# A change to a kernel

A Trainium2 kernel in Tile. Each change is traced through the code before it is run; then its result is given, and at the end why.

## The inputs

From the reference program:

~~~python
D_MODEL = 1024
BATCH = 1
SEQ = 256
DEPTH = 2
N_EVEN = (DEPTH + 1) // 2
N_ODD = DEPTH // 2
POOL_WINDOWS = (2, 4, 8, 16)
POOL_GROUPS = 4
POOL_WIDTH = D_MODEL // 2
POOL_GDIM = POOL_WIDTH // POOL_GROUPS
SGU_GROUPS = 4
SGU_WIDTH = D_MODEL // 2
SGU_GDIM = SGU_WIDTH // SGU_GROUPS
SGU_CHUNK = 128
EVEN_IN = POOL_WIDTH + 2 * SGU_WIDTH
EVEN_MIX = POOL_WIDTH + SGU_WIDTH
NSA_HEADS = 8
NSA_KV_GROUPS = 2
NSA_HPG = NSA_HEADS // NSA_KV_GROUPS
NSA_HEAD_DIM = 64
NSA_WIDTH = NSA_HEADS * NSA_HEAD_DIM
NSA_KV_WIDTH = NSA_KV_GROUPS * NSA_HEAD_DIM
CMP_BLOCK = 32
CMP_STRIDE = 16
CMP_HIDDEN = 128
SEL_BLOCK = 64
SEL_TOPK = 16
WINDOW = 512
Q_BLOCK = 128
FORCE_SCORE = 1.0e4
ROPE_THETA = 500000.0
ROPE_DIM = NSA_HEAD_DIM // 4
RET_HEADS = 4
RET_HEAD_DIM = 128
RET_WIDTH = RET_HEADS * RET_HEAD_DIM
RET_CHUNK = 128
RET_THETA = 10000.0
ODD_IN = NSA_WIDTH + 6 * NSA_KV_WIDTH + 3 * NSA_HEADS + 4 * RET_WIDTH
ODD_MIX = NSA_WIDTH + RET_WIDTH
NEG_INF = -1.0e30
N_MOD = 9
def setup_inputs(seed=0):
    out = dict(first_inputs(seed))
    for name, value in second_inputs(seed + 1).items():
        if name != "x":
            out[name + "_2"] = value
    return out
def setup_inputs(seed=0):
    import zlib
    import numpy as np
    out = dict(_drawn_inputs(seed))
    spreads = {}
    factors = {'ev_sgu_ln_g': 2.706,
     'ev_sgu_ln_b': 6.956,
     'od_cmp_k_pos': 8.0,
     'norm_g_2': 4.208,
     'da_subln_2': 8.0,
     'ga_q_norm_2': 8.0,
     'ga_k_norm_2': 8.0}
    for name, (base, spread) in spreads.items():
        noise = np.random.default_rng([zlib.crc32(name.encode()), seed]).standard_normal(out[name].shape)
        drawn = base * np.exp(spread * noise) if base else spread * noise
        out[name] = __import__('jax').numpy.asarray(drawn.astype(out[name].dtype))
    for name, factor in factors.items():
        out[name] = (out[name] * factor).astype(out[name].dtype)
    return out
~~~

## The kernel

This version passes the check below. Parts that the changes do not touch are left out, as marked.

~~~python
import math
from contextlib import contextmanager
import numpy as np
import concourse.bass as bass
import concourse.tile as tile
from concourse import mybir
F32 = mybir.dt.float32
F32R = mybir.dt.float32r
I32 = mybir.dt.int32
AF = mybir.ActivationFunctionType
ALU = mybir.AluOpType
AX = mybir.AxisListType
PSUM = bass.MemoryType.PSUM
P = 128
D = 1024
KD = D // P
T = 256
F = 2816
NF = F // P
# ... lines 20 to 44 stand in the diff
        nc, wp = self.nc, self.wp
        raw = wp.tile([P, 1024], F32, name="raw", tag="raw", bufs=RAW)
        nc.sync.dma_start(raw, src)
        hi = wp.tile([P, 1024], F32R, name="whi", tag="hi", bufs=RING)
        lo = wp.tile([P, 1024], F32R, name="wlo", tag="lo", bufs=RING)
        nc.scalar.copy(hi, raw)
        nc.vector.tensor_sub(lo, raw, hi.bitcast(F32))
        return (hi.rearrange("p (a b) -> p a b", a=a), lo.rearrange("p (a b) -> p a b", a=a))
    def mm3(self, out, lh, ll, rh, rl, first, last):
        mm = self.nc.tensor.matmul
        mm(out, lh, rh, start=first, stop=False)
        mm(out, lh, rl, start=False, stop=False)
        mm(out, ll, rh, start=False, stop=last)
# ... lines 58 to 64 left out
        nc.vector.tensor_scalar(m, ss, scale, eps, op0=ALU.mult, op1=ALU.add)
# ... lines 66 to 68 left out
    def square_sum(self, x, weight=1.0):
# ... lines 70 to 80 left out
    def residual(self, y, tt, g, eps, weight=1.0):
        nc = self.nc
        x = self.x[tt]
        ss = self.square_sum(y, weight)
        yg = []
        for n in range(2):
            t = self.t("bt", name="yg")
            nc.vector.tensor_tensor(t, y[n], g[:, n * 512:n * 512 + 512], op=ALU.mult)
            yg.append(t)
        r = self.power(ss, eps / weight ** 2)
        for n in range(2):
            h = slice(n * 512, n * 512 + 512)
            nc.vector.scalar_tensor_tensor(x[:, h], yg[n], r, x[:, h], op0=ALU.mult, op1=ALU.add)
    def rms(self, tt):
        nc = self.nc
# ... lines 96 to 148 stand in the diff
        res = []
        for k in range(KD):
            ps = self.t(tag, name="tps")[:, :n]
            for tt in range(ntt):
                nc.tensor.transpose(ps[:, tt * P:tt * P + P], src(tt, k), self.ident)
            t = self.t(out, dt=F32R, name="yhl")
            hi, lo = t[:, :n], t[:, n:]
            nc.scalar.copy(hi, ps)
            nc.vector.tensor_sub(lo, ps, hi.bitcast(F32))
            res.append((hi, lo))
        return res
# ... lines 160 to 162 left out
        nc.scalar.activation(t, g, AF.Tanh, scale=0.5)
# ... lines 164 to 168 left out
    def parts(self, tag, h, n):
        nc = self.nc
        hh = self.t(tag, dt=F32R, name="hh")[:, :n]
        nc.scalar.copy(hh, h)
# ... lines 173 to 179 stand in the diff
            hh, hl = parts
            for tt in tts:
                for n in range(2):
# ... lines 183 to 223 stand in the diff
                w = self.weight(down(0, f // 2), 2)
# ... lines 225 to 249 stand in the diff
    def project_steps(self, xt, tts, w, n, ps, tail=0):
        wts = []
        def part(kp, i, kk):
            k = 2 * kp + kk
            s = slice(tts[i] * P, tts[i] * P + P)
            wt = wts[kp]
            self.mm3(ps[i][:, :n], xt[k][0][:, s], xt[k][1][:, s], wt[0][:, kk, :n], wt[1][:, kk, :n], k == 0, k == KD - 1)
        m, q = len(tts), KD // 2
        for kp in range(q - tail):
# ... lines 259 to 263 left out
        for kp in range(q - tail, q):
# ... lines 265 to 271 left out
    def project_streams(self, xt, w, ps):
        wts = [None] * 4
        for s in range(2):
            banks = ps(s)
            for kp in range(KD // 2):
                if s == 0:
                    wts[kp] = self.weight(w(kp), 2)
                for kk in range(2):
                    k = 2 * kp + kk
                    for i in range(2):
                        c = slice((2 * s + i) * P, (2 * s + i) * P + P)
# ... lines 283 to 292 stand in the diff
        for tt in range(4):
            self.x.append(cp.tile([P, D], F32, name=f"x{tt}"))
        for tt in range(2):
            nc.sync.dma_start(self.x[tt], a["x"][tt])
        self.ident = cp.tile([P, P], F32, name="ident")
# ... lines 298 to 304 left out
    def col(self, base):
        return lambda k: self.cols[:, base + k:base + k + 1]
# ... lines 307 to 323 left out
        for tt in range(2):
# ... lines 325 to 337 left out
    def ada_setup(self):
        nc, cp = self.nc, self.cp
# ... lines 340 to 346 stand in the diff
        self.ada_done = 0
    def ada(self, n):
        nc = self.nc
        for _ in range(n):
# ... lines 351 to 365 left out
    def modulation(self, l, k, s):
        assert self.ada_done >= (l * 9 + k + 2) * KD
        return (lambda kk: self.mcol[:, l, k + 1, s, kk:kk + 1], lambda kk: self.mcol[:, l, k, s, kk:kk + 1])
    def gates(self, l, k, streams, tag):
        nc = self.nc
        assert self.ada_done >= (l * 9 + k + 3) * KD
        b = C_NORMG + (l * 6 + 2 * (k // 3) + 1) * 8
        out = []
# ... lines 374 to 380 stand in the diff
                                        gc[:, 4 * h:4 * h + 4].unsqueeze(2).to_broadcast([P, 4, P]), op=ALU.mult)
                ps = self.t(tag, name="gps")
                nc.tensor.matmul(ps, self.ones, d.rearrange("p a b -> p (a b)"), start=True, stop=True)
                nc.scalar.copy(g[:, h * 512:h * 512 + 512], ps)
            out.append(g)
        return out
    def gelu2(self, out, x, n):
# ... lines 388 to 392 left out
        nc.scalar.activation(s, s, AF.Tanh, scale=math.sqrt(2 / math.pi))
# ... lines 394 to 404 stand in the diff
        for tt in range(2):
            v = self.t("av", name="v")
            self.gelu2(v, pv[tt], 512)
            bs = self.st(6)
# ... lines 409 to 427 left out
        sb = self.t("cst", (1, 512), name="sgu_b")
        nc.sync.dma_start(sb, a["sgu_b"])
        av = []
        for tt in range(2):
            t = self.t("av", name="a")
            nc.scalar.copy(t, pa[tt])
            av.append(t)
# ... lines 435 to 441 stand in the diff
            d = self.t("df", (P, T), name="diff")
# ... lines 443 to 449 stand in the diff
            nc.scalar.activation(t[:, :T], ps2, AF.Copy, scale=sc)
            nc.vector.scalar_tensor_tensor(t[:, T:], ps2, sc, t[:, :T].bitcast(F32), op0=ALU.mult, op1=ALU.subtract)
# ... lines 452 to 458 stand in the diff
            u = self.t("u", (P, T))
            self.gelu2(u, ps, T)
            ut.append(u)
            d = pool(c)
            if c:
                yt.append(pool_out(c - 1, last))
            last = d
# ... lines 466 to 472 stand in the diff
                nc.tensor.matmul(o, self.ones[:1], sb[:, gs], start=False, stop=True)
            y = self.t("df", (P, T), name="yb")
# ... lines 475 to 478 left out
            yt.append((t[:, :T], t[:, T:]))
# ... lines 480 to 487 stand in the diff
        x1, x2 = xv[:, :, :half], xv[:, :, half:2 * half]
# ... lines 489 to 496 left out
        nc.vector.tensor_tensor(x1, x1, t[1], op=ALU.subtract)
# ... lines 498 to 507 stand in the diff
                t = self.t("L", name="z" + name)[:, :n]
                nc.scalar.activation(t, ps[tt][:, :n], AF.Copy, scale=scale)
                z[name].append(t)
        def chunk(*args):
# ... lines 512 to 518 stand in the diff
        mask = self.t("msk", (P, T), name="mask")
# ... lines 520 to 529 left out
        for tt in range(2):
# ... lines 531 to 533 left out
        for tt in range(2):
            self.rope_half(z["q"][tt], 8, 64, 8, 64, tt)
        chunk(2, "wg", 280)
        for tt in range(2):
# ... lines 538 to 541 left out
        kt = [[self.t("L", (P, 2, T), name="kt") for _ in range(2)] for _ in range(2)]
# ... lines 543 to 547 left out
        qt = []
# ... lines 549 to 562 left out
        def compress(i):
# ... lines 564 to 576 left out
            blk = self.t("A", (P, 16, 2, 15), name="blk")
            for g in range(2):
                base = src[g]
# ... lines 580 to 593 stand in the diff
                    nc.scalar.activation(kct[r, par].rearrange("p g n -> p (g n)"), ps[r], AF.Copy, scale=0.5)
            else:
                for g in range(2):
# ... lines 597 to 603 stand in the diff
        def ret_steps():
# ... lines 605 to 620 left out
        for _ in range(2):
# ... lines 622 to 628 left out
        yc = [self.t("L", name="yc") for _ in range(2)]
        state = {}
        def scores_cmp(t):
# ... lines 632 to 648 left out
            pc = self.t("A", (P, 8, 32), name="pc")
            nc.gpsimd.memset(pc, 0.0)
            nc.vector.tensor_tensor(pc[:, :, :15], scp, cf.unsqueeze(2).to_broadcast([P, 8, 15]), op=ALU.mult)
# ... lines 652 to 658 stand in the diff
            nc.scalar.copy(pct, ps)
            state["pct", t] = pct
            state["o", t] = self.t("o", (P, 8, 64))
        def scores(t, h):
            nk = t + 1
            ts = slice(t * P, t * P + P)
            gate = z["wg"][t][:, 256:280].rearrange("p (h c) -> p h c", c=3)
# ... lines 666 to 679 left out
            state[t, h] = pt
# ... lines 681 to 687 stand in the diff
            pT = self.t("A", (P, 2, T), name="pT")
            if h % 2:
                nc.vector.tensor_copy(pT[:, :, :nk * P], tps[:, :, :nk * P])
# ... lines 691 to 711 left out
        for _ in ret:
# ... lines 713 to 716 left out
        yd = [self.t("L", name="yd") for _ in range(2)]
        sr = []
        for h in range(4):
# ... lines 720 to 726 left out
            s = self.t("A", name="rs")[:, :384]
            dc = decay[h // 2][:, h % 2]
            nc.vector.tensor_tensor(s[:, :T], ps[:, :T], dc, op=ALU.mult)
# ... lines 730 to 736 stand in the diff
                s = sr[h]
                if tt == 0:
                    nc.tensor.matmul(po[:, h], s[:, :P], z["rv"][0][:, hs], start=True, stop=True)
# ... lines 740 to 742 left out
            for h in range(4):
                bs = self.st(6)
                nc.vector.bn_stats(bs, po[:, h])
                nc.vector.bn_aggr(mv[:, 2 * h:2 * h + 2], bs)
            r = self.rstd(mv.rearrange("p (h c) -> p c h", c=2)[:, 1], 4, 1.0, 1e-5)
# ... lines 748 to 756 stand in the diff
        nc.tensor.matmul(ps, q, k, start=True, stop=True)
        nm, s = self.st(1), self.st(1)
        nc.vector.tensor_reduce(nm, ps, axis=AX.X, op=ALU.max, negate=True)
        p = self.t("A", name="p")[:, :nk]
        nc.scalar.activation(p, ps, AF.Exp, bias=nm, accum_out=s)
        return p, s
# ... lines 763 to 769 stand in the diff
        nc.scalar.copy(pT[:, :n], tps[:, :n])
        for j, kt in enumerate(kts):
            nc.tensor.matmul(o, pT[:, j], v(kt), start=j == 0, stop=j == n - 1)
    def da_mixer(self):
# ... lines 774 to 787 stand in the diff
# ... lines 788 to 791 left out
        nlam = self.t("nlam", (P, 1))
        nc.vector.tensor_tensor(nlam, le[:, 1:2], le[:, 0:1], op=ALU.subtract)
        nc.vector.tensor_single_scalar(nlam, nlam, 0.2, op=ALU.subtract)
        sub = self.t("sub", (P, 1))
        nc.sync.dma_start(sub, a["subln"])
# ... lines 797 to 803 stand in the diff
            z = self.t("rz", (P, T), name="z")
            zs = self.t("rz", (P, T), name="zs")
            scale = 0.125 if which == 0 else 1.0
# ... lines 807 to 823 left out
        po, s0s, probs, ys, yt = {}, {}, {}, {}, []
        def keys(qt):
            return (0, 1, 2, 3) if qt < 2 else (2, 3)
        def att_scores(h, qt):
# ... lines 828 to 834 left out
            nc.vector.scalar_tensor_tensor(c1, c1, s0, nlam, op0=ALU.mult, op1=ALU.mult)
            nc.vector.tensor_copy(s0s[h][:, qt:qt + 1], s0)
            nc.vector.scalar_tensor_tensor(p0, p1, c1, p0, op0=ALU.mult, op1=ALU.add)
# ... lines 838 to 852 stand in the diff
# ... lines 853 to 857 left out
# ... lines 858 to 864 stand in the diff
            nc.scalar.activation(hi, ps, AF.Copy, scale=sub)
            nc.vector.scalar_tensor_tensor(lo, ps, sub, hi.bitcast(F32), op0=ALU.mult, op1=ALU.subtract)
            yt.append((hi, lo))
# ... lines 868 to 870 left out
        for n in range(len(seq) + 1):
# ... lines 872 to 876 left out
            if n >= 1:
                h, qt = seq[n - 1]
                att_values(h, qt)
                if qt == 3:
                    finish(h)
# ... lines 882 to 890 stand in the diff
        sv = src.rearrange("p (h w) -> p h w", w=w)
# ... lines 892 to 894 left out
        sb = cs[:, 1].rearrange("p (m two) -> p m two", two=2)
# ... lines 896 to 902 left out
    def ga_mixer(self):
        nc, a = self.nc, self.a
        cs = self.t("cs", (P, 2, 2, P))
# ... lines 906 to 912 stand in the diff
            nc.scalar.copy(z, ps)
            zv = z.rearrange("p (h d) -> p h d", d=P)
            sq = self.t("z", name="sq")[:, :w]
# ... lines 916 to 926 left out
# ... lines 927 to 933 stand in the diff
                v.append(t)
            src = [heads(ps[i][:, :T], 2, 2 * s + i, 1) for i in range(2)]
# ... lines 936 to 952 stand in the diff
                nc.vector.tensor_copy(t, tp)
                qT.append(t)
            yield
        for _ in query_steps(0):
# ... lines 957 to 959 left out
        po, sm, probs = {}, {}, {}
        def att_scores(hb, hh, qt):
            probs[hb, hh, qt], s = self.scores(qT[hb * 4 + hh][:, qt * P:qt * P + P], kt[hb], 512)
            if hh == 0:
                sm[hb, qt] = self.st(4)
# ... lines 965 to 971 stand in the diff
        seq = [(hb, hh, qt) for hb in range(2) for qt in range(2) for hh in range(4)]
        for n in range(len(seq) + 1):
            if n < len(seq):
                att_scores(*seq[n])
            if n < 6:
# ... lines 977 to 986 stand in the diff
            for tt in range(out.shape[0]):
                self.nc.sync.dma_start(out[tt], self.x[tt])
            return True
# ... lines 990 to 1022 stand in the diff
            for i in range(2):
                k = 6 * i
                n = 1 if l == 1 and i == 1 else 2
                if n == 2:
# ... lines 1027 to 1053 stand in the diff
    Program(tc, a, stop).run()
# ... lines 1055 to 1092 left out
        lo = np.maximum(t + 1 - w, 0)
# ... lines 1094 to 1106 left out
    tt = np.arange(T).reshape(2, P).T[:, :, None]
# ... lines 1108 to 1119 left out
    qk = w[:, :2048].reshape(D, 16, P)[:, :, perm].reshape(D, 2048)
# ... lines 1121 to 1152 left out
~~~

## The check

Each version is built for the chip and then run in the instruction-level simulator with its race detector on. The run must end, and the outputs must be finite and agree with the reference within bounds. A version can fail by a data race, a semaphore race, a deadlock, NaN or inf, wrong values, a read of memory that it has not written, or a refusal by the build. The simulator fills memory that was never written with NaN and refuses most reads of bytes that still belong to an earlier tile. Tile gives a tile its slot at its first write; tiles of one tag take their slots in the order in which the code first writes them, while other ready work may be reordered; a deadlock over slots is found when the kernel is built.

## Change 1, to the kernel above

~~~diff
--- before.py
+++ after.py
@@ -20,25 +20,30 @@
 EPS = 1e-6
 BIG = 1.0e30
 RAW, RING, TAIL = 3, 5, 3
+BANKS = {"t": 2, "p": 2, "S": 3, "o": 1}
+SHARED = {"xt": 16, "full": 2, "xs": 3}
 NCOL = 32 + 4 + 144 + 96
 C_MIXPRE, C_FFNPRE, C_PSCALE, C_ADAB, C_NORMG = 0, 16, 32, 36, 180
 class Program:
     def __init__(self, tc, a, stop=None):
         self.tc, self.nc, self.a, self.stop = tc, tc.nc, a, stop
     @contextmanager
-    def phase(self, name, psum, sbuf):
-        tc = self.tc
-        self.bufs = {**psum, **sbuf}
-        with tc.tile_pool(name=name + "_p", bufs=1, space=PSUM, reuse_waits="tile") as pp, \
-                tc.tile_pool(name=name + "_s", bufs=1, reuse_waits="tile") as sp:
-            self.pp, self.sb, self.psum = pp, sp, psum
+    def phase(self, name, sbuf):
+        with self.tc.tile_pool(name=name, bufs=1, reuse_waits="tile") as self.sb:
+            self.bufs = sbuf
             yield
     def t(self, tag, shape=(P, 512), dt=F32, name=None):
         name = name or tag
-        if isinstance(self.bufs[tag], str):
-            tag = self.bufs[tag]
-        pool = self.pp if tag in self.psum else self.sb
-        return pool.tile(list(shape), dt, name=name, tag=tag, bufs=self.bufs[tag])
+        pool, bufs = self.sb, self.bufs
+        if tag in BANKS:
+            pool, bufs = self.pp, BANKS
+        elif tag in SHARED:
+            pool, bufs = self.cp, SHARED
+        elif isinstance(bufs[tag], str):
+            tag = bufs[tag]
+            if tag in SHARED:
+                pool, bufs = self.cp, SHARED
+        return pool.tile(list(shape), dt, name=name, tag=tag, bufs=bufs[tag])
     def st(self, n=1):
         return self.stp.tile([P, 8], F32, name="st", tag="st", bufs=40)[:, :n]
     def weight(self, src, a):
@@ -96,53 +101,85 @@
         x = self.x[tt]
         halves = [x[:, n * 512:n * 512 + 512] for n in range(2)]
         r = self.power(self.square_sum(halves), EPS)
-        t = self.cp.tile([P, D], F32, name="xs", tag="xs", bufs=3)
+        t = self.t("xs", (P, D))
         for n in range(2):
             nc.vector.tensor_scalar(t[:, n * 512:n * 512 + 512], halves[n], r, None, op0=ALU.mult)
         self.xs[tt] = t
-    def update(self, y, g, eps, weight=1.0, last=False):
-        for tt in range(len(y)):
-            self.residual(y[tt], tt, g[tt // 2], eps, weight)
-            if last:
-                self.nc.sync.dma_start(self.a["out"][tt], self.x[tt])
-            elif tt == 1:
-                for i in range(2):
-                    self.rms(i)
-    def norm_t(self, streams, tag):
-        nc = self.nc
-        two = len(streams) == 2
-        res = []
+    def streams_of(self, i):
+        l, k = divmod(i, 2)
+        if l < 2:
+            return [(self.col((C_FFNPRE if k else C_MIXPRE) + 8 * l), None)]
+        l, k = divmod(i - 4, 3)
+        return [self.modulation(l, 3 * k, s) for s in range(1 if i == 9 else 2)]
+    def next_norm(self):
+        self.at += 1
+        self.coming, self.fresh = [], True
         for _ in range(KD):
-            if two:
-                res.append((self.t("xt", dt=F32R, name="xh"), self.t("xt", dt=F32R, name="xl")))
+            if self.at >= 4 and self.at < 9:
+                self.coming.append((self.t("xt", dt=F32R, name="xh"), self.t("xt", dt=F32R, name="xl")))
             else:
                 t = self.t("xt", dt=F32R, name="xhl")
-                res.append((t[:, :T], t[:, T:]))
-        for si, (acol, bcol) in enumerate(streams):
-            sc = []
-            for tt in (2 * si, 2 * si + 1):
-                if tt not in self.xs:
-                    self.rms(tt)
-                sc.append(self.xs.pop(tt))
-            for k0 in range(0, KD, 2):
-                ps = self.t(tag, (P, 2, T), name="tps")
-                for k in range(2):
-                    for tt in range(2):
-                        nc.tensor.transpose(ps[:, k, tt * P:tt * P + P], sc[tt][:, (k0 + k) * P:(k0 + k + 1) * P], self.ident)
-                for k in range(2):
-                    kk = k0 + k
-                    hi, lo = res[kk]
-                    if two:
-                        hi, lo = hi[:, si * T:si * T + T], lo[:, si * T:si * T + T]
-                    if bcol is None:
-                        nc.scalar.activation(hi, ps[:, k], AF.Copy, scale=acol(kk))
-                        nc.vector.scalar_tensor_tensor(lo, ps[:, k], acol(kk), hi.bitcast(F32), op0=ALU.mult, op1=ALU.subtract)
-                    else:
-                        full = self.t("full", (P, T))
-                        nc.scalar.activation(full, ps[:, k], AF.Identity, scale=acol(kk), bias=bcol(kk))
-                        nc.vector.tensor_copy(hi, full)
-                        nc.vector.tensor_tensor(lo, full, hi.bitcast(F32), op=ALU.subtract)
-        return res
+                self.coming.append((t[:, :T], t[:, T:]))
+    def norm_t(self, si, tag="t"):
+        nc = self.nc
+        streams = self.streams_of(self.at)
+        acol, bcol = streams[si]
+        sc = []
+        for tt in (2 * si, 2 * si + 1):
+            if tt not in self.xs:
+                self.rms(tt)
+            sc.append(self.xs.pop(tt))
+        for k0 in range(0, KD, 2):
+            ps = self.t(tag, (P, 2, T), name="tps")
+            for k in range(2):
+                for tt in range(2):
+                    last = nc.tensor.transpose(ps[:, k, tt * P:tt * P + P], sc[tt][:, (k0 + k) * P:(k0 + k + 1) * P], self.ident)
+            for k in range(2):
+                kk = k0 + k
+                hi, lo = self.coming[kk]
+                if len(streams) == 2:
+                    hi, lo = hi[:, si * T:si * T + T], lo[:, si * T:si * T + T]
+                if bcol is None:
+                    nc.scalar.activation(hi, ps[:, k], AF.Copy, scale=acol(kk))
+                    nc.vector.scalar_tensor_tensor(lo, ps[:, k], acol(kk), hi.bitcast(F32), op0=ALU.mult, op1=ALU.subtract)
+                else:
+                    full = self.t("full", (P, T))
+                    nc.scalar.activation(full, ps[:, k], AF.Identity, scale=acol(kk), bias=bcol(kk))
+                    nc.vector.tensor_copy(hi, full)
+                    nc.vector.tensor_tensor(lo, full, hi.bitcast(F32), op=ALU.subtract)
+        return last
+    def take(self):
+        self.fresh = False
+        return self.coming
+    def update(self, part, n, y, g, eps, weight=1.0):
+        last = len(y) - 2
+        def parts(tt, r):
+            for i in r:
+                part(tt, i)
+        def res(tt):
+            self.residual(y[tt], tt, g[tt // 2], eps, weight)
+            if self.at == 9:
+                self.nc.sync.dma_start(self.a["out"][tt], self.x[tt])
+        def x_norm():
+            if self.at < 9:
+                self.rms(0)
+                self.rms(1)
+                if not self.fresh:
+                    self.next_norm()
+                return self.norm_t(0)
+        parts(0, range(n))
+        parts(1, range(n))
+        if last:
+            parts(2, range(n))
+        res(0)
+        res(1)
+        ins = x_norm()
+        if last:
+            parts(3, range(n // 2))
+            with self.tc.issue_after(ins.ins):
+                parts(3, range(n // 2, n))
+            res(2)
+            res(3)
     def split_t(self, src, ntt, tag, out):
         nc = self.nc
         n = ntt * P
@@ -173,7 +210,7 @@
         hl = self.t(tag, dt=F32R, name="hl")[:, :n]
         nc.vector.tensor_sub(hl, h, hh.bitcast(F32))
         return hh, hl
-    def ffn256(self, xt, gate, up, down, ada=0):
+    def ffn256(self, xt, gate, up, down, ada=0, after=None):
         acc = None
         held = []
         def lower(f, parts, w, tts):
@@ -183,41 +220,51 @@
                     s = slice(tt * P, tt * P + P)
                     self.mm3(acc[tt][n], hh[:, s], hl[:, s], w[0][:, n], w[1][:, n], f == 0, f == NF - 1)
         for f in range(NF):
-            ps = self.t("gu", (P, 2, T))
+            ps = self.t("tp"[f % 2], (P, 2, T), name="gu")
             for j, src in enumerate((gate(f), up(f))):
                 w = self.weight(src, 8)
                 for k in range(KD):
                     self.mm3(ps[:, j], w[0][:, k], w[1][:, k], xt[k][0], xt[k][1], k == 0, k == KD - 1)
             parts = self.parts("hp", self.hidden("tmp", ps[:, 0], ps[:, 1], T), T)
             if acc is None:
-                acc = [[self.t("acc", name="y") for _ in range(2)] for _ in range(2)]
+                acc = [[self.t(b, name="y") for b in bs] for bs in ("SS", "So")]
             if f in range(1, NF - TAIL + 1):
                 lower(*held.pop(0), range(2))
             held.append((f, parts, self.weight(down(f), 2)))
             self.ada(ada * (f + 1) // NF - ada * f // NF)
-        for tt in range(2):
-            for h in held:
-                lower(*h, (tt,))
-        return acc
-    def ffn512(self, xt, gate, up, down, ada=0):
+        if after:
+            after()
+        return lambda tt, i: lower(*held[i], (tt,)), TAIL, acc
+    def ffn512(self, xt, gate, up, down, ada=0, first=(0,), between=None):
         acc = None
         hid, prev, w = [], None, None
+        start = []
+        def upper(ps, wt, h):
+            for j in range(2):
+                for k in range(KD):
+                    self.mm3(ps[j][:, h], wt[j][0][:, k], wt[j][1][:, k], xt[k][0][:, h], xt[k][1][:, h], k == 0, k == KD - 1)
         def lower(f, parts, w):
             hh, hl = parts
             for tt in range(4):
                 s = slice(tt * P, tt * P + P)
                 self.mm3(acc[tt], hh[:, s], hl[:, s], w[0][:, f % 2], w[1][:, f % 2], f == 0, f == NF - 1)
+        def banks(f):
+            return [self.t("tp"[f % 2], name="gu") for _ in range(2)], [self.weight(src, 8) for src in (gate(f), up(f))]
+        for f in range(2):
+            start.append(banks(f))
+        for i, si in enumerate(first):
+            for b in start:
+                upper(*b, slice(si * T, si * T + T))
+            if i == 0:
+                between()
         for f in range(NF):
-            ps = [self.t("gu") for _ in range(2)]
-            wt = [self.weight(src, 8) for src in (gate(f), up(f))]
-            for h in ((slice(0, T), slice(T, 2 * T)) if f < 2 else (slice(0, 2 * T),)):
-                for j in range(2):
-                    for k in range(KD):
-                        self.mm3(ps[j][:, h], wt[j][0][:, k], wt[j][1][:, k], xt[k][0][:, h], xt[k][1][:, h], k == 0, k == KD - 1)
+            ps, wt = start[f] if f < 2 else banks(f)
+            if f >= 2:
+                upper(ps, wt, slice(0, 2 * T))
             hid.append(self.hidden("hid", ps[0], ps[1], 512))
             parts = self.parts("tmp", hid[-1], 512)
             if acc is None:
-                acc = [self.t("acc", name="y0") for _ in range(4)]
+                acc = [self.t(b, name="y0") for b in "SSSo"]
             if prev:
                 lower(*prev)
             if f % 2 == 0:
@@ -225,25 +272,24 @@
             prev = (f, parts, w)
             self.ada(ada // 2 * (f + 1) // NF - ada // 2 * f // NF)
         lower(*prev)
-        acc1 = [self.t("gu", name="y1") for _ in range(4)]
-        tail = NF - 8
+        acc1 = [self.t(b, name="y1") for b in "ttpp"]
+        tail = NF - 2 * TAIL
         held = []
+        def part(tt, i):
+            f, parts, w = held[i]
+            s = slice(tt * P, tt * P + P)
+            self.mm3(acc1[tt], parts[0][:, s], parts[1][:, s], w[0][:, f % 2], w[1][:, f % 2], f == 0, f == NF - 1)
         for f in range(NF):
             parts = self.parts("tmp" if f < tail else "hid", hid[f], 512)
             if f % 2 == 0:
                 w = self.weight(down(1, f // 2), 2)
+            held.append((f, parts, w))
             if f < tail:
                 for tt in range(4):
-                    s = slice(tt * P, tt * P + P)
-                    self.mm3(acc1[tt], parts[0][:, s], parts[1][:, s], w[0][:, f % 2], w[1][:, f % 2], f == 0, False)
+                    part(tt, 0)
+                held.pop()
                 self.ada(ada // 2 * (f + 1) // tail - ada // 2 * f // tail)
-            else:
-                held.append((f, parts, w))
-        for tt in range(4):
-            s = slice(tt * P, tt * P + P)
-            for f, parts, w in held:
-                self.mm3(acc1[tt], parts[0][:, s], parts[1][:, s], w[0][:, f % 2], w[1][:, f % 2], False, f == NF - 1)
-        return [[acc[tt], acc1[tt]] for tt in range(4)]
+        return part, 2 * TAIL, [[acc[tt], acc1[tt]] for tt in range(4)]
     def project(self, xt, tts, w, n, ps, tail=0):
         for _ in self.project_steps(xt, tts, w, n, ps, tail):
             pass
@@ -283,10 +329,22 @@
                         self.mm3(banks[i], xt[k][0][:, c], xt[k][1][:, c], wts[kp][0][:, kk], wts[kp][1][:, kk], k == 0, k == KD - 1)
             yield s, banks
     def out_proj(self, yt, w, banks):
-        ntt = len(banks[0])
-        for n in range(2):
-            self.project(yt, range(ntt), lambda kp: w(n, kp), 512, banks[n], tail=2 * n)
-        return [[banks[0][tt], banks[1][tt]] for tt in range(ntt)]
+        banks = [[self.t(b, name="yo") for b in bs] for bs in banks]
+        m, q = len(banks[0]), KD // 2
+        self.project(yt, range(m), lambda kp: w(0, kp), 512, banks[0])
+        wts = []
+        def part(tt, i):
+            kp = i + q - TAIL
+            for kk in range(2):
+                k = 2 * kp + kk
+                s = slice(tt * P, tt * P + P)
+                self.mm3(banks[1][tt], yt[k][0][:, s], yt[k][1][:, s], wts[kp][0][:, kk], wts[kp][1][:, kk], k == 0, k == KD - 1)
+        for kp in range(q):
+            wts.append(self.weight(w(1, kp), 2))
+            if kp < q - TAIL:
+                for tt in range(m):
+                    part(tt, kp - q + TAIL)
+        return part, TAIL, [[banks[0][tt], banks[1][tt]] for tt in range(m)]
     def setup(self):
         nc, a, cp = self.nc, self.a, self.cp
         self.x = []
@@ -340,7 +398,7 @@
         self.cond = cp.tile([P, 2, D], F32, name="cond")
         nc.sync.dma_start(self.cond, self.a["cond"].to_broadcast([P, 2 * D]).rearrange("p (s d) -> p s d", s=2))
         for s in range(2):
-            t = cp.tile([P, D], F32, name="ct", tag="xs", bufs=3)
+            t = self.t("xs", (P, D), name="ct")
             nc.scalar.activation(t, self.cond[:, s], AF.Tanh, scale=0.5)
             nc.vector.scalar_tensor_tensor(self.cond[:, s], t, 1.0, self.cond[:, s], op0=ALU.add, op1=ALU.mult)
         self.mcol = cp.tile([P, 2, 9, 2, KD], F32, name="mcol")
@@ -374,7 +432,7 @@
         for s in range(streams):
             gc = self.st(KD)
             nc.vector.tensor_tensor(gc, self.mcol[:, l, k + 2, s], self.cols[:, b:b + KD], op=ALU.mult)
-            g = self.cp.tile([P, D], F32, name="gate", tag="xs", bufs=3)
+            g = self.t("xs", (P, D), name="gate")
             for h in range(2):
                 d = self.t("diag", (P, 4, P))
                 nc.vector.tensor_tensor(d, self.ident.unsqueeze(1).to_broadcast([P, 4, P]),
@@ -394,11 +452,13 @@
         nc.vector.scalar_tensor_tensor(out, s, 1.0, x, op0=ALU.add, op1=ALU.mult)
     def even_mixer(self):
         nc, a = self.nc, self.a
-        xt = self.norm_t([(self.col(C_MIXPRE), None)], "gu")
+        self.next_norm()
+        self.norm_t(0)
+        xt = self.take()
         self.rope_tables()
-        pv = [self.t("acc", name="pv") for _ in range(2)]
+        pv = [self.t("p", name="pv") for _ in range(2)]
         self.project(xt, range(2), lambda kp: a["ev_w_in_x"][1, kp], 512, pv)
-        pa = [self.t("acc", name="pa") for _ in range(2)]
+        pa = [self.t("S", name="pa") for _ in range(2)]
         self.project(xt, range(2), lambda kp: a["ev_w_in_x"][0, kp], 512, pa)
         lng, lnb = self.bcast("row", "sgu_ln", 0, 512), self.bcast("row", "sgu_ln", 1, 512)
         vn = []
@@ -435,7 +495,7 @@
         ut = []
         def pool(g):
             gs = slice(g * P, g * P + P)
-            ps = self.t("gu", name="dps")[:, :T]
+            ps = self.t("t", name="dps")[:, :T]
             nc.tensor.matmul(ps[:, :P], av[0][:, gs], band[g][:, :P], start=True, stop=True)
             nc.tensor.matmul(ps[:, P:], av[0][:, gs], band[g][:, P:T], start=True, stop=False)
             nc.tensor.matmul(ps[:, P:], av[1][:, gs], band[g][:, T:T + P], start=False, stop=True)
@@ -443,7 +503,7 @@
             nc.vector.tensor_copy(d, ps)
             return d
         def pool_out(g, d):
-            ps2 = self.t("gu", name="yps")[:, :T]
+            ps2 = self.t("t", name="yps")[:, :T]
             nc.tensor.matmul(ps2, pw[:, g], d, start=True, stop=True)
             t = self.t("yt", dt=F32R, name="yhl")
             sc = self.cols[:, C_PSCALE + g:C_PSCALE + g + 1]
@@ -452,7 +512,7 @@
             return (t[:, :T], t[:, T:])
         yt = []
         for c in range(4):
-            ps = self.t("acc", name="ups")[:, :T]
+            ps = self.t("p", name="ups")[:, :T]
             w = self.weight(a["ev_w_in_u"][c], 8)
             for k in range(KD):
                 self.mm3(ps, w[0][:, k], w[1][:, k], xt[k][0], xt[k][1], k == 0, k == KD - 1)
@@ -466,7 +526,7 @@
         yt.append(pool_out(3, last))
         for g in range(4):
             gs = slice(g * P, g * P + P)
-            ps = self.t("gu", name="mps")[:, :T]
+            ps = self.t("t", name="mps")[:, :T]
             for tt in range(2):
                 o = ps[:, tt * P:tt * P + P]
                 nc.tensor.matmul(o, vn[tt][:, gs], ws[:, g], start=True, stop=False)
@@ -480,8 +540,7 @@
         self.ada_setup()
         for tt in range(2):
             nc.sync.dma_start(self.x[2 + tt], a["ctx"][tt])
-        banks = [[self.t("acc", name="yo") for _ in range(2)] for _ in range(2)]
-        return self.out_proj(yt, lambda n, kp: a["ev_w_out"][n, kp], banks)
+        return self.out_proj(yt, lambda n, kp: a["ev_w_out"][n, kp], ("SS", "So"))
     def rope_half(self, x, heads, width, half, base, tt):
         nc = self.nc
         xv = x.rearrange("p (h w) -> p h w", w=width)
@@ -498,10 +557,10 @@
         nc.vector.tensor_tensor(x2, t[2], t[0], op=ALU.add)
     def odd_mixer(self):
         nc, a = self.nc, self.a
-        xt = self.norm_t([(self.col(C_MIXPRE + 8), None)], "tp")
+        xt = self.take()
         z = {}
         def chunk_steps(i, name, n, scale=1.0):
-            ps = [self.t("pr", name="zps") for _ in range(2)]
+            ps = [self.t("p", name="zps") for _ in range(2)]
             yield from self.project_steps(xt, range(2), lambda kp: a["od_w_in"][i, kp], n, ps)
             z[name] = []
             for tt in range(2):
@@ -512,7 +571,7 @@
             for _ in chunk_steps(*args):
                 pass
         def pair_t(src, gw):
-            ps = self.t("tp", name="tps")[:, :T]
+            ps = self.t("t", name="tps")[:, :T]
             for tt in range(2):
                 nc.tensor.transpose(ps[:, tt * P:tt * P + P], src[tt][:, gw], self.ident)
             return ps
@@ -580,14 +639,14 @@
                 v = bass.AP(tensor=base.tensor, offset=base.offset, ap=[list(base.ap[0]), [2, 16], [16, 15]])
                 nc.vector.tensor_tensor(blk[:, :, g], v, cpos[:, i].unsqueeze(2).to_broadcast([P, 16, 15]), op=ALU.add)
             yield
-            ps = self.t("tp", name="hps")[:, :30]
+            ps = self.t("t", name="hps")[:, :30]
             for j in range(16):
                 nc.tensor.matmul(ps, w1[j // 8][:, j % 8], blk[:, j].rearrange("p g n -> p (g n)"), start=j == 0, stop=j == 15)
             h = self.t("A", name="ch")[:, :30]
             self.gelu2(h, ps, 30)
             yield
             if i == 0:
-                ps = self.t("tp", name="kps")[:, :30]
+                ps = self.t("t", name="kps")[:, :30]
                 nc.tensor.matmul(ps, cw2[:, 0], h, start=True, stop=True)
                 for par in range(2):
                     r = slice(64 * par, 64 * par + 64)
@@ -597,7 +656,7 @@
                     rep = self.t("A", (P, 4, 32), name="rep")
                     nc.vector.memset(rep, 0.0)
                     nc.vector.tensor_copy(rep[:, :, :15], h[:, g * 15:g * 15 + 15].unsqueeze(1).to_broadcast([P, 4, 15]))
-                    ps = self.t("tp", name="vps")[:, :64]
+                    ps = self.t("t", name="vps")[:, :64]
                     nc.tensor.matmul(ps, rep.rearrange("p m n -> p (m n)"), cw2[:, 1, :64], start=True, stop=True)
                     for m in range(4):
                         nc.scalar.activation(vbd[32 * m:32 * m + 32, g, m], ps[32 * m:32 * m + 32], AF.Copy, scale=0.5)
@@ -652,7 +711,7 @@
             state["pc", t] = pc
         def values_cmp(t):
             pc = state["pc", t]
-            ps = self.t("tp", (P, 2, P), name="tps")
+            ps = self.t("t", (P, 2, P), name="tps")
             for g in range(2):
                 nc.tensor.transpose(ps[:, g], pc[:, 4 * g:4 * g + 4].rearrange("p h n -> p (h n)"), self.ident)
             pct = self.t("pct", (P, 2, P))
@@ -681,7 +740,7 @@
         def values(t, h):
             nk, g = t + 1, h // 4
             pt, o, pct = state.pop((t, h)), state["o", t], state["pct", t]
-            tps = self.t("tp", (P, 2, T), name="tps")
+            tps = self.t("t", (P, 2, T), name="tps")
             for b in range(2):
                 for j in range(nk):
                     nc.tensor.transpose(tps[:, b, j * P:j * P + P], pt[:, b, j * P:j * P + P], self.ident)
@@ -730,7 +789,7 @@
             nc.vector.tensor_tensor(s[:, T:], ps[:, T:], dc[:, :P], op=ALU.mult)
             sr.append(s)
         for tt in range(2):
-            po = self.t("o", (P, 4, P), name="po")
+            po = self.t("o", (P, 4, P), name="o")
             mv = self.st(8)
             for h in range(4):
                 hs = slice(h * P, h * P + P)
@@ -748,9 +807,8 @@
             for h in range(4):
                 nc.vector.tensor_scalar(yd[tt][:, h * P:h * P + P], po[:, h], mv[:, 2 * h:2 * h + 1], r[:, h:h + 1], op0=ALU.subtract, op1=ALU.mult)
             nc.vector.tensor_tensor(yd[tt], yd[tt], z["rg"][tt], op=ALU.mult)
-        yt = self.split_t(lambda tt, k: (yc, yd)[k // 4][tt][:, k % 4 * P:k % 4 * P + P], 2, "tp", "xt")
-        banks = [[self.t(n, name="yo") for _ in range(2)] for n in ("pr", "S")]
-        return self.out_proj(yt, lambda n, kp: a["od_w_out"][n, kp], banks)
+        yt = self.split_t(lambda tt, k: (yc, yd)[k // 4][tt][:, k % 4 * P:k % 4 * P + P], 2, "t", "xt")
+        return self.out_proj(yt, lambda n, kp: a["od_w_out"][n, kp], ("pp", "SS"))
     def scores(self, q, k, nk):
         nc = self.nc
         ps = self.t("S", name="sps")[:, :nk]
@@ -763,7 +821,7 @@
     def values(self, o, p, v, kts):
         nc = self.nc
         n = len(kts)
-        tps = self.t("tp", (P, 4, P), name="tps")
+        tps = self.t("t", (P, 4, P), name="tps")
         for j in range(n):
             nc.tensor.transpose(tps[:, j], p[:, j * P:j * P + P], self.ident)
         pT = self.t("A", (P, 4, P), name="pT")
@@ -774,14 +832,16 @@
         nc, a = self.nc, self.a
         cs = self.t("cs", (P, 2, T))
         nc.sync.dma_start(cs, a["da_rope"])
-        xt = self.norm_t([self.modulation(0, 3, s) for s in range(2)], "tp")
+        xt = self.take()
         v = [[None, None] for _ in range(4)]
         for c in range(2):
-            for s, ps in self.project_streams(xt, lambda kp: a["da_w_v"][c, kp], lambda s: [self.t(("pr", "S")[s], name="vps") for _ in range(2)]):
+            for s, ps in self.project_streams(xt, lambda kp: a["da_w_v"][c, kp], lambda s: [self.t("Sp"[s], name="vps") for _ in range(2)]):
                 for i in range(2):
                     t = self.t("v")
                     nc.scalar.copy(t, ps[i])
                     v[2 * s + i][c] = t
+                if c == 0 and s == 0:
+                    self.norm_t(1)
         lam = self.bcast("lam", "lam", 0, 256).rearrange("p (i j d) -> p i j d", i=2, j=2)
         lp = self.t("lam", (P, 2, 64), name="lp")
         nc.vector.tensor_tensor(lp, lam[:, :, 0], lam[:, :, 1], op=ALU.mult)
@@ -797,7 +857,7 @@
         nc.vector.tensor_single_scalar(sub, sub, 0.8, op=ALU.mult)
         qs, ks = {}, {}
         def project(h, which):
-            ps = self.t("pr", name="qps")
+            ps = self.t("p", name="qps")
             w = self.weight(a["da_w_qk"][which, h], 8)
             for k in range(KD):
                 self.mm3(ps, w[0][:, k], w[1][:, k], xt[k][0], xt[k][1], k == 0, k == KD - 1)
@@ -838,15 +898,15 @@
             probs[h, qt] = p0
         def att_values(h, qt):
             if qt == 0:
-                po[h] = self.t("po", (P, 4, P))
+                po[h] = self.t("o", (P, 4, P))
             self.values(po[h][:, qt], probs.pop((h, qt)), lambda kt: v[kt][h // 4][:, h % 4 * P:h % 4 * P + P], keys(qt))
         def finish(h):
-            o = self.cp.tile([P, 4, P], F32, name="o", tag="xs", bufs=3)
+            o = self.t("xs", (P, 4, P), name="o")
             nc.scalar.copy(o, po.pop(h))
             e = self.st(4)
             nc.vector.tensor_tensor(e, s0s[h], s0s[h], op=ALU.mult)
             nc.vector.tensor_single_scalar(e, e, EPS, op=ALU.mult)
-            sq = self.cp.tile([P, 4, P], F32, name="sq", tag="xs", bufs=3)
+            sq = self.t("xs", (P, 4, P), name="sq")
             nc.gpsimd.tensor_tensor(sq, o, o, op=ALU.mult)
             ss = self.st(4)
             nc.vector.tensor_reduce(ss, sq, axis=AX.X, op=ALU.add)
@@ -858,7 +918,7 @@
             ys[h] = o
         def transpose(h):
             o = ys.pop(h)
-            ps = self.t("tp", name="tps")
+            ps = self.t("t", name="tps")
             for tt in range(4):
                 nc.tensor.transpose(ps[:, tt * P:tt * P + P], o[:, tt], self.ident)
             hi, lo = self.t("yt", dt=F32R, name="yh"), self.t("yt", dt=F32R, name="yl")
@@ -882,9 +942,8 @@
                 if qt == 1 and h:
                     transpose(h - 1)
         transpose(7)
-        g = self.gates(0, 3, 2, "pr")
-        banks = [[self.t(n, name="yo") for n in tags] for tags in (("S", "S", "S", "po"), ("tp", "tp", "pr", "pr"))]
-        return self.out_proj(yt, lambda n, kp: a["da_w_out"][n, kp], banks), g
+        g = self.gates(0, 3, 2, "p")
+        return self.out_proj(yt, lambda n, kp: a["da_w_out"][n, kp], ("SSSo", "ttpp")), g
     def rope_pairs(self, out, src, cs, heads, w):
         nc = self.nc
         n = heads * w
@@ -906,7 +965,7 @@
         nc.sync.dma_start(cs, a["ga_rope"])
         qn = self.t("qn", (P, 2, P))
         nc.sync.dma_start(qn, a["qk_norm"].to_broadcast([P, 2 * P]).rearrange("p (a b) -> p a b", a=2))
-        xt = self.norm_t([self.modulation(1, 3, s) for s in range(2)], "tp")
+        xt = self.take()
         def heads(ps, n, tt, which):
             w = n * P
             z = self.t("z")[:, :w]
@@ -927,7 +986,7 @@
             self.rope_pairs(o, z, cs[:, tt], n, P)
             return o
         v, kt, qT = [], [], []
-        for s, ps in self.project_streams(xt, lambda kp: a["ga_w_in"][2, kp], lambda s: [self.t(("pr", "S")[s], name="kv") for _ in range(2)]):
+        for s, ps in self.project_streams(xt, lambda kp: a["ga_w_in"][2, kp], lambda s: [self.t("Sp"[s], name="kv") for _ in range(2)]):
             for i in range(2):
                 t = self.t("v", (P, T))
                 nc.scalar.copy(t, ps[i][:, T:])
@@ -936,17 +995,19 @@
             if s == 0:
                 kt = [self.t("kt") for _ in range(2)]
             for g in range(2):
-                tp = self.t("tp", name="tps")[:, :T]
+                tp = self.t("t", name="tps")[:, :T]
                 for i in range(2):
                     nc.tensor.transpose(tp[:, i * P:i * P + P], src[i][:, g * P:g * P + P], self.ident)
                 nc.vector.tensor_copy(kt[g][:, s * T:s * T + T], tp)
+            if s == 0:
+                self.norm_t(1)
         def query_steps(c):
-            ps = [self.t("pr", name="q") for _ in range(2)]
+            ps = [self.t("p", name="q") for _ in range(2)]
             yield from self.project_steps(xt, range(2), lambda kp: a["ga_w_in"][c, kp], 512, ps)
             src = [heads(ps[tt], 4, tt, 0) for tt in range(2)]
             yield
             for h in range(4):
-                tp = self.t("tp", name="tps")[:, :T]
+                tp = self.t("t", name="tps")[:, :T]
                 for tt in range(2):
                     nc.tensor.transpose(tp[:, tt * P:tt * P + P], src[tt][:, h * P:h * P + P], self.ident)
                 t = self.t("qt", (P, T))
@@ -965,7 +1026,7 @@
             nc.vector.reciprocal(sm[hb, qt][:, hh:hh + 1], s)
         def att_values(hb, hh, qt):
             if hh == 0:
-                po[hb, qt] = self.t("po", (P, 4, P))
+                po[hb, qt] = self.t("o", (P, 4, P))
             self.values(po[hb, qt][:, hh], probs.pop((hb, hh, qt)), lambda j: v[j][:, hb * P:hb * P + P], range(4))
             if hh == 3:
                 nc.vector.tensor_tensor(y[qt][hb].rearrange("p (h d) -> p h d", d=P), po[hb, qt], sm[hb, qt].unsqueeze(2).to_broadcast([P, 4, P]), op=ALU.mult)
@@ -977,10 +1038,9 @@
                 next(more, None)
             if n >= 1:
                 att_values(*seq[n - 1])
-        g = self.gates(1, 3, 1, "pr")
-        yt = self.split_t(lambda tt, k: y[tt][k // 4][:, k % 4 * P:k % 4 * P + P], 2, "tp", "yt")
-        banks = [[self.t(n, name="yo") for _ in range(2)] for n in ("S", "pr")]
-        return self.out_proj(yt, lambda n, kp: a["ga_w_out"][n, kp], banks), g
+        g = self.gates(1, 3, 1, "p")
+        yt = self.split_t(lambda tt, k: y[tt][k // 4][:, k % 4 * P:k % 4 * P + P], 2, "t", "yt")
+        return self.out_proj(yt, lambda n, kp: a["ga_w_out"][n, kp], ("SS", "pp")), g
     def dump(self, name):
         if name == self.stop:
             out = self.a["x4"] if "x4" in self.a else self.a["out"]
@@ -990,33 +1050,36 @@
         return False
     def run(self):
         tc = self.tc
-        with tc.tile_pool(name="const", bufs=1) as self.cp, tc.tile_pool(name="wts", bufs=1) as self.wp, tc.tile_pool(name="stat", bufs=1) as self.stp:
+        with tc.tile_pool(name="const", bufs=1) as self.cp, tc.tile_pool(name="wts", bufs=1) as self.wp, tc.tile_pool(name="stat", bufs=1) as self.stp, \
+                tc.tile_pool(name="banks", bufs=1, space=PSUM) as self.pp:
             if not self.first():
                 self.second()
     def first(self):
         nc, a = self.nc, self.a
-        self.xs = {}
+        self.xs, self.at, self.fresh = {}, -1, False
         self.setup()
         for l in range(2):
             if l == 0:
-                ph = self.phase("even", {"gu": 3, "acc": 4}, {"rope": 4, "xt": 8, "yt": 8, "cst": 7, "row": 2, "av": 4, "u": 4, "df": 3, "gl": 3, "bt": 4, "g": 1})
+                ph = self.phase("even", {"rope": 4, "yt": 8, "cst": 7, "row": 2, "av": 4, "u": 4, "df": 3, "gl": 3, "bt": 4, "g": 1})
             else:
-                ph = self.phase("odd", {"tp": 2, "S": 2, "o": 1, "pr": 2}, {"xt": 8, "L": 19, "A": 6, "rt": 4, "qk": 4, "gl": 1, "row": 1, "bt": 4, "g": 1,
+                ph = self.phase("odd", {"L": 19, "A": 6, "rt": 4, "qk": 4, "gl": 1, "row": 1, "bt": 4, "g": 1,
                                 "msk": 2, "cmsk": 2, "flag": 1, "kct": 1, "pct": 2})
             with ph:
                 y = self.odd_mixer() if l else self.even_mixer()
                 g = self.bcast("g", "mix_post", l, D)
-                self.update(y, [g], EPS)
+                self.update(*y, [g], EPS)
                 if self.dump(f"mix{l}"):
                     return True
-            with self.phase(f"ffn{l}", {"gu": 3, "acc": 4}, {"xt": 8, "tmp": 6, "hp": 10, "bt": 4, "g": 1, "aw": 2, "aj": 1}):
-                xt = self.norm_t([(self.col(C_FFNPRE + 8 * l), None)], "gu")
-                y = self.ffn256(xt, lambda f: a["w_gate"][l, f], lambda f: a["w_up"][l, f], lambda f: a["w_down"][l, f], 12)
+            with self.phase(f"ffn{l}", {"tmp": 6, "hp": 10, "bt": 4, "g": 1, "aw": 2, "aj": 1}):
+                y = self.ffn256(self.take(), lambda f: a["w_gate"][l, f], lambda f: a["w_up"][l, f], lambda f: a["w_down"][l, f], 12, self.context if l else None)
                 g = self.bcast("g", "ffn_post", l, D)
-                self.update(y, [g], 4 * EPS)
+                self.update(*y, [g], 4 * EPS)
                 if self.dump(f"ffn{l}"):
                     return True
         return False
+    def context(self):
+        self.next_norm()
+        self.norm_t(1)
     def second(self):
         nc, a = self.nc, self.a
         for l in range(2):
@@ -1027,27 +1090,29 @@
                     sb = {"hid": 22, "tmp": 10, "diag": "tmp", "bt": "tmp", "aw": 2, "aj": 1}
                 else:
                     sb = {"tmp": 6, "hp": 10, "diag": "tmp", "bt": 4}
-                with self.phase(f"b{l}f{i}", {"gu": 4, "acc": 4}, {"full": 3, "xt": 8 * n, **sb}):
-                    xt = self.norm_t([self.modulation(l, k, s) for s in range(n)], "gu")
-                    g = self.gates(l, k, n, "gu")
+                with self.phase(f"b{l}f{i}", sb):
                     up = (lambda f: a["f_in"][l, i, f], lambda f: a["f_in"][l, i, NF + f])
+                    g = []
                     if n == 2:
-                        y = self.ffn512(xt, *up, lambda h, f: a["f_out"][l, i, h, f], 24 if l else 48)
+                        def between():
+                            if self.at > 4:
+                                self.norm_t(1, "S")
+                            g.extend(self.gates(l, k, 2, "S"))
+                        y = self.ffn512(self.take(), *up, lambda h, f: a["f_out"][l, i, h, f], 24 if l else 48, (1, 0) if self.at == 4 else (0, 1), between)
                     else:
-                        y = self.ffn256(xt, *up, lambda f: a["f_out1"][f])
-                    self.update(y, g, 4 * EPS, 0.5, n == 1)
+                        g.extend(self.gates(l, k, 1, "S"))
+                        y = self.ffn256(self.take(), *up, lambda f: a["f_out1"][f])
+                    self.update(*y, g, 4 * EPS, 0.5)
                     if self.dump(f"b{l}ffn{i}"):
                         return
                 if i == 0:
                     if l == 0:
-                        ph = self.phase("da", {"tp": 2, "S": 3, "pr": 2, "po": 1}, {"full": 2, "xt": 16, "yt": 16, "v": 8, "q": 2, "k": 4, "rz": 4, "A": 7,
-                                        "cs": 1, "lam": "rz", "nlam": 1, "sub": 1, "diag": "A", "bt": "A"})
+                        ph = self.phase("da", {"yt": 16, "v": 8, "q": 2, "k": 4, "rz": 4, "A": 7, "cs": 1, "lam": "rz", "nlam": 1, "sub": 1, "diag": "A", "bt": "A"})
                     else:
-                        ph = self.phase("ga", {"tp": 2, "S": 3, "pr": 2, "po": 1}, {"full": 3, "xt": 16, "yt": 8, "v": 4, "kt": 2, "qt": 8, "y": 4, "A": 7, "z": 8,
-                                        "cs": 1, "qn": 1, "diag": "A", "bt": "z"})
+                        ph = self.phase("ga", {"yt": 8, "v": 4, "kt": 2, "qt": 8, "y": 4, "A": 7, "z": 8, "cs": 1, "qn": 1, "diag": "A", "bt": "z"})
                     with ph:
                         y, g = (self.da_mixer, self.ga_mixer)[l]()
-                        self.update(y, g, EPS)
+                        self.update(*y, g, EPS)
                         if self.dump(f"b{l}mix"):
                             return
 def build(tc, a, stop=None):
~~~

### Trace

1. Diff in order.
 - Constants, `phase`, `t`: one PSUM pool `banks` with t2, p2, S3, o1. `xt` (16) and `full` (2) move to the const pool, where `xs` (3) already was.
 - `streams_of`, `next_norm`, `norm_t(si)`, `take`: the next norm is indexed by `self.at`, one stream per call.
 - `update`: runs the tail matmuls itself, then `res`, then the next norm, with `issue_after` on part of tile 3.
 - `ffn256`, `ffn512`, `out_proj`: return `(part, count, banks)`. `ffn512` starts two f trips early around `between`.
 - Mixers: tag renames, `take()`, and `norm_t(1)` inside the first stream pass.
 - `run`, `first`, `context`, `second`: pools, `after`, `between`.

2. Bank count. 2+2+3+1 = 8, and PSUM has eight 2 KiB banks. The largest printed tiles, `(P, 2, T)`, `(P, 8, 64)` and `(P, 4, P)`, are 2048 bytes each. The `banks` pool opens once, outside all phases, so no second PSUM pool overlaps it. Left-out lines may name PSUM tags; they are not shown and are not judged.

3. Does `self.at` stay in step? It is -1 at first, then 0 even, 1 ffn0, 2 odd, 3 ffn1, 4 b0f0, 5 da, 6 b0f1, 7 b1f0, 8 ga, 9 b1f1. `streams_of(2)` gives divmod (1,0), column `C_MIXPRE+8`; 3 gives `C_FFNPRE+8`; 5 gives `modulation(0,3,s)`; 7 gives (1,0); 9 gives `modulation(1,6,0)`, one stream. `next_norm` makes hi/lo pairs for 4..8 and split tiles otherwise, matching `len(streams) == 2`. In ffn1 `context` advances at to 4 and sets `fresh`; `update` then skips `next_norm` by `if not self.fresh` and fills stream 0. `take()` clears the flag before each later update.

4. Ada asserts, now reached earlier. After ffn0 and ffn1 the count is 24. `context` runs after the f loop and needs 16. Gates (0,0) need 24. After b0f0 the count is 72, and at=5 needs 40. Gates (0,3) need 48; at=6 needs 64; gates (0,6) need 72. b0f1 adds 48, giving 120: at=7 needs 88, gates (1,0) 96. b1f0 adds 24, giving 144: at=8 needs 112, gates (1,3) 120, at=9 136, gates (1,6) 144. None fires. In `ffn512` both ada halves finish before the return, since the second divides by `tail` = 16 and reaches `ada // 2` at f=15.

5. Tail indices. `out_proj`: q=4, TAIL=3. At kp=0, `part(tt, -1)` gives kp = -1+4-3 = 0, so k==0 starts the bank. Update passes i=0..2, giving kp 1..3; k=7 stops. `ffn512`: for f<16 `held` has one entry, used as index 0 and popped; afterwards it holds f=16..21, n=6, and f=21 stops. `w[0][:, f % 2]` keeps parity because the pair tile is loaded at even f and 16 is even. `ffn256`: f=0 appends, f=1..19 each pop one, and f=20,21 only append, leaving 19, 20, 21; `lower(*held[i], (tt,))` receives the four arguments it takes.

6. Weight ring of 5. An `ffn512` start holds gate and up for f=0 and 1, four tiles; the down weight at f=0 is the fifth. `between` loads no weight. f=1 takes no new one. f=2 needs three more (gate, up and down), and the pairs of f=0 and f=1 were read before. In `project_streams` four are held across `norm_t(1)`, which loads none. The tails hold three. The new start weights wait on those, whose readers stand earlier in the code.

7. `hid`, 22 slots. At f=16, `hid[0..15]` have had their last reads; the tail takes 12 tiles, within 16 freed. `tmp` serves `diag` and `bt` with nothing of the tail left in it.

8. `xt`, 16 slots. Does a new norm wait on tiles read later? At x_norm in `ffn512`, every upper matmul precedes it. In odd: 8 for x, 8 for `yt`; the next 8 need the x tiles, already projected. `context` takes 16: 8 were odd's `yt` or idle, 8 are ffn1's, last read at f=21 before `after()`. In da and ga `yt` has its own tag. No cycle.

9. `xs`, 3 slots. In a two-stream update gates g0 and g1 hold two; rms(0) takes the third, and rms(1) needs g0, whose last reader is res(1), placed before. g1 waits only for res(3). In `between`, rms(2) and rms(3) come first, then gates reuse slots as transposes finish. da's `o`/`sq` pairs are as before.

10. Banks in the update. After `ffn512` or da, tiles 0 and 1 hold S+t each, tile 2 S+p, tile 3 o+p. `norm_t(0)` uses t, freed by res(0) and res(1). The PE sequence in the code is parts 0,1,2, then transposes, then three or one of tile 3, then the rest through `issue_after(ins.ins)`. Do those transposes need tile 3? They need `self.xs` 0 and 1, the t banks and xt slots, none depending on parts(3). Since those transposes need nothing of parts(3), the added edge closes no loop. With 4 tiles at becomes 5..8, so `ins` is never None where used. That `transpose` returns an object with `.ins` rests on the builder; the Trainium skill does not say.

11. `ffn512` start. Banks t,t,p,p are written in that order. The halves of one bank form separate groups: the second `start=True` clears the bits but not the data ("PSUM — Partial Sum Buffer"), and the first half has already received k=7. So nothing accumulates wrongly. For at=4 the order is (1, 0), both halves normed in ffn1. For 6 and 7 it is (0, 1), and `self.at > 4` runs `norm_t(1, "S")` before the second half is read. S is then free for gates and for `acc` "SSSo".

12. Are unwritten xt halves read? In da, stream 0 reads `c` below 256; `norm_t(1)` runs after its yield with c==0, before stream 1 resumes. `project(h)` over the whole width is later. In ga the `s == 0` branch does the same, and query steps come after the loop. b1f1 has one stream, T wide.

13. x rows. res(2) and res(3) update x[2], x[3] after `norm_t(0)`, and rms(2) is called only in the next phase. In ffn1 the context rows are untouched by update, so norming them early reads the loaded values. Output is written when at==9, which only the last update sees; ga calls `res` at 8.

14. Space. b phases lose 1 KiB of `full`, ga likewise, and da is unchanged. Odd gains 8 `xt` slots (16 KiB) and 2 KiB of `full`; its `rt`, `qk`, `gl` and `row` shapes are left out, so its total cannot be formed. Even and the ffn phases gain the same and hold visibly less than the hid phase.

15. Even mixer PSUM: pv on p, pa on S, then ups on p after v is copied out; pool and mps on t. Output S,S,S,o needs pa released, and its copies precede. Odd output p,p,S,S follows its readers. Operands and engines are the old ones; the transposes stay fp32 to fp32.

16. Weighing. No certain fault was met. The riskiest new access is stream 1's `xt` halves, written after stream 0's matmuls; `if self.at > 4: self.norm_t(1, "S")` in `between` and the `s == 0` calls in the mixers close it. The remaining doubt is odd's space and a slot cycle in unprinted lines. The forecast is a pass.

Verdict before the run: it passes the check (chance of passing: 82 in 100).

### Result

The version passed the check.

## Why change 1 passed

A near version deadlocked:

~~~text
DeadlockException: Deadlock detected!
Tile whi_12866 (needed by I-12868, InstTensorCopy from kernel.py::55) is waiting for a slot of tag 'hi' of pool 'wts' (bufs=5); all of that tag's slots are held by whi_12490, whi_12496, whi_12504, whi_12510, whi_12824.
Tile raw_12960 (needed by I-12961, InstDMACopy from kernel.py::52) is waiting for a slot of tag 'raw' (without tag= or offset=, a tile's tag is its name) of pool 'wts' (bufs=3); all of that tag's slots are held by raw_12864, raw_12870, raw_12946.
Tile tps_12634 (needed by I-12635, InstMatmult from kernel.py::136) is waiting for a slot of tag 't' of pool 'banks' (bufs=2); all of that tag's slots are held by gu_12486, gu_12487.
[cut]
~~~

From that version to this one:

~~~diff
--- before.py
+++ after.py
@@ -1097,5 +1097,5 @@
                         def between():
                             if self.at > 4:
-                                self.norm_t(1)
+                                self.norm_t(1, "S")
                             g.extend(self.gates(l, k, 2, "S"))
                         y = self.ffn512(self.take(), *up, lambda h, f: a["f_out"][l, i, h, f], 24 if l else 48, (1, 0) if self.at == 4 else (0, 1), between)
~~~

The riskiest place is the early start of `ffn512`. `for f in range(2): start.append(banks(f))` takes both `t` banks and both `p` banks. Each bank gets one half of its columns before `between()` runs. It is released only after `hidden` reads it, which needs the other half, and that half's `xt` columns come from `norm_t(1, ...)`.

The deciding rule, from the message and the code, is that a tile cannot wait for a slot whose holder is finished only by work that needs that tile.

The near version calls `self.norm_t(1)`, whose default tag is `t`. Its message names exactly this pair: `tps_12634` waits for tag `t`, held by `gu_12486` and `gu_12487`. The full `hi` and `raw` tags (`whi_12866`, `raw_12960`) are likely later work backed up behind the same cycle, since four weights stay held for the two starts.

In this version `norm_t(1, "S")` takes banks that the start does not hold. `S` has three slots. Their earlier tiles are accumulators read by the residuals of the preceding `update`, and `acc` is allocated only after the loop over `first`. At `self.at == 4` both halves come from `context` and `update`, so `between` only runs `gates` on `S`.

On a chip. No chip run of this version is shown, and a pass in the simulator leaves that open.

The trace in hindsight. The forecast was right. Step 11 decides it: it lists "Banks t,t,p,p" and calls `S` free, but never asks what tag `t` would do there, so the cycle is only half closed.

Step 14 is false: "b phases lose 1 KiB of `full`". b1f1 has n = 1, so its `xt` was `8 * n` = 8 slots and is now 16: plus 16 KiB, minus 1 KiB, a net gain of 15 KiB. Its claim that even holds "visibly less" is a guess, as `cst` and `rope` shapes are not all printed.

Step 4 rests on the left-out body of `ada`. The pass settles the doubts over odd's space, unprinted slot cycles and `.ins`.

To carry over. When a change opens accumulation banks early and runs other work before they are complete, list the slots held at that point, and check that the work completing them takes its tiles from a tag with a slot that can be freed first.
